# A change to a kernel

A Trainium2 kernel in raw Bass. Each change is traced through the code before it is run; then its result is given, and at the end why.

## The inputs

From the reference program:

~~~python
D_MODEL = 1024
BATCH = 1
SEQ = 512
DEPTH = 2
CHUNK = 64
LEFT_CHUNKS = 8
BAND_CHUNKS = LEFT_CHUNKS + 1
BAND_LEN = BAND_CHUNKS * CHUNK
HEAD_DIM = 64
MIX_A_WIDTH = D_MODEL // 2
MIX_B_WIDTH = D_MODEL - MIX_A_WIDTH
A_HEADS = MIX_A_WIDTH // HEAD_DIM
MAX_REL = 2 * CHUNK
SSM_GROUP = 16
SSM_GROUPS = MIX_B_WIDTH // SSM_GROUP
SSM_STATE = 64
DT_MIN = 1e-3
DT_MAX = 1e-1
C_WIDTH = D_MODEL
C_HEADS = C_WIDTH // HEAD_DIM
SB_BLOCK = 128
D_FF = -(-8 * D_MODEL // (3 * 256)) * 256
DEEPNORM_ALPHA = (2 * DEPTH) ** 0.25
DEEPNORM_BETA = (8 * DEPTH) ** -0.25
LN_EPS = 1e-5
N_EVEN = (DEPTH + 1) // 2
N_ODD = DEPTH // 2
EVEN_IN = 3 * MIX_A_WIDTH + MIX_B_WIDTH
ODD_IN = 3 * C_WIDTH
kernel_name = "hybrid_chunkattn_s5_stickbreak_deepnorm"
~~~

The reference program's inputs, by name, type and shape:

~~~text
x: float32 [1, 512, 1024]
even_w_in: float32 [1, 1024, 2048]
even_rel_bias: float32 [1, 8, 257]
ssm_lambda_re: float32 [1, 32, 64]
ssm_lambda_im: float32 [1, 32, 64]
ssm_b_re: float32 [1, 32, 64, 16]
ssm_b_im: float32 [1, 32, 64, 16]
ssm_c_re: float32 [1, 32, 16, 64]
ssm_c_im: float32 [1, 32, 16, 64]
ssm_d: float32 [1, 32, 16]
ssm_log_dt: float32 [1, 32]
ssm_glu_w: float32 [1, 512, 512]
ssm_glu_b: float32 [1, 512]
even_w_out: float32 [1, 1024, 1024]
odd_w_in: float32 [1, 1024, 3072]
odd_w_out: float32 [1, 1024, 1024]
ffn_w1: float32 [2, 1024, 2816]
ffn_w3: float32 [2, 1024, 2816]
ffn_w2: float32 [2, 2816, 1024]
ln_mix_g: float32 [2, 1024]
ln_mix_b: float32 [2, 1024]
ln_ffn_g: float32 [2, 1024]
ln_ffn_b: float32 [2, 1024]
~~~

## The kernel

This version passes the check below. Parts that the changes do not touch are left out, as marked.

~~~python
import math
from contextlib import ExitStack
import numpy as np
import concourse.bass as bass
from concourse import mybir
P = 128
D = 1024
S = 512
KT = D // P
NT = S // P
DFF = 2816
FT = DFF // P
WA = 512
AT = WA // P
HD = 64
A_HEADS = WA // HD
C_HEADS = D // HD
CHUNK = 64
MAX_REL = 2 * CHUNK
NREL = 2 * MAX_REL + 1
G, GI, PS = 32, 16, 64
PAIRS = G // 2
GQ = G // AT
PQ = PAIRS // AT
L = P // GI
NC = S // L
ALPHA = 4.0 ** 0.25
EPS = 1e-5
QSCALE = HD ** -0.5
MASKED = 1e30
WB = 1024
RAW = 3
WS = 5
TAIL = 4
LAST_TAIL = 5
PLAIN = 2
# ... lines 37 to 50 stand in the diff
F32R = mybir.dt.float32r
AX = mybir.AxisListType
TWO_PI_1 = 6.28125
TWO_PI_2 = math.floor((2 * math.pi - TWO_PI_1) * 2 ** 20) / 2 ** 20
TWO_PI_3 = float(np.float32(2 * math.pi - TWO_PI_1 - TWO_PI_2))
ROUNDER = 1.5 * 2.0 ** 23
PI_BELOW = 3.1415925
HEAD_PAIRS = C_HEADS // 2
PIECE = (((3, 0),), ((2, 0), (0, 384)), ((1, 0),))
PIECE_W = (512, 512, 256)
PIECES = 3 * HEAD_PAIRS
def build(nc, x, even_w_in, rel, lam_re, lam_im, b_re, b_im, c_re, c_im, d_skip, log_dt, glu_w, glu_b,
          even_w_out, odd_w_in, odd_w_out, w1, w3, w2, ln_mix_g, ln_mix_b, ln_ffn_g, ln_ffn_b, out):
    loads, load_of, users = [], [], []
    def block_of(src):
        users.append([len(load_of)])
        load_of.append(len(loads))
        loads.append(src)
    def feature_tile(w, c0):
        block_of(w[:, c0:c0 + P].rearrange("(k p) n -> p k n", p=P))
    def tiles_of(w, r0, c0, cols, n):
        return w[r0:r0 + n * P, c0:c0 + cols].rearrange("(k p) n -> p k n", p=P)
    def row_tiles(w, r0, c0, cols):
        block_of(tiles_of(w, r0, c0, cols, WB // cols))
    ewi, ewo = even_w_in[0], even_w_out[0]
    owi, owo = odd_w_in[0], odd_w_out[0]
    for m in range(AT):
        feature_tile(ewi, 3 * WA + m * P)
    for b in range(4):
        row_tiles(ewi, b * 2 * P, 2 * WA, WA)
    for m in range(AT):
        feature_tile(ewi, m * P)
        feature_tile(ewi, WA + m * P)
    GLU = len(load_of)
    for b in range(2):
        block_of(glu_w[0][:, b * 256:(b + 1) * 256].rearrange("(k p) n -> p k n", p=P))
    EOUT = len(load_of)
# ... lines 88 to 95 left out
    P1, P4, P2, P5, P6, P7, P3 = range(7)
    HALF0, HALF1, FULL = "half 0", "half 1", "full"
    BATCHES = JOINED // 2
    G_ORDER = [16, 17] + list(range(2 * JOINED, FREE_TILES)) + list(range(18, FT))
    G_PLAIN = len(G_ORDER)
    TAILS = (TAIL, LAST_TAIL)
    def unit_of(name):
# ... lines 103 to 107 left out
        return (P1, P2, P3, P4, P5, P6, P7)[int(name[0]) - 1], int(name[2:])
# ... lines 109 to 111 left out
    GS = 7 * BATCHES
    SUMS = ("3t", "1t", "2t", "4t"), ("1s", "3s", "N", "L")
    def ffn_blocks(layer):
# ... lines 115 to 123 left out
        for kind, part in UNITS[layer]:
# ... lines 125 to 130 left out
            elif kind == P1:
                row_tiles(w2[layer], 2 * part * P, 0, S)
            elif kind == P3:
                row_tiles(w2[layer], (JOINED + 2 * part) * P, S, S)
            elif kind in (P2, P4):
                if part not in lower_left:
                    lower_left[part] = len(loads)
                    loads.append(tiles_of(w2[layer], (JOINED + 2 * part) * P, 0, S, 2))
# ... lines 139 to 166 left out
    def landed(b):
        return w_landed[load_of[b] % RAW], 16 * (load_of[b] // RAW + 1)
# ... lines 169 to 172 left out
    def out_block(layer, kind, b):
        return out_first(layer) + UNITS[layer].index((kind, b))
# ... lines 175 to 181 left out
    def t_sum_upto(layer, name):
        return 4 * BATCHES * layer + sums_listed(layer, SUMS[0]).index(name) + 1
    def g_sum_upto(layer, name):
        return 4 * BATCHES * layer + sums_listed(layer, SUMS[1]).index(name) + 1
    def read_at(layer, p):
        return UNITS[layer].index((p, BATCHES - 1)) + READ_BEHIND[p]
    def read_before(layer, u):
        return [p for p in READS if read_at(layer, p) == u]
    def read_upto(layer, p):
        in_order = sorted(READS, key=lambda other: read_at(layer, other))
        return 2 * (len(READS) * layer + in_order.index(p) + 1)
    def half_slot(layer, s):
        return (2 * slot(FFN[layer] + PLAIN_BLOCKS) + s) % HALVES
    READS = (P1, P5, P6, P7)
    READ_BEHIND = {P1: 3, P5: WS, P6: WS, P7: WS}
    def turn_of(i, p):
        if p == P4:
            return 7 * (i + 1) - (i == SEVENS - 1)
        return 0 if (i, p) == (0, P1) else 7 * i + p - 1
    def products_upto(layer, i, p):
        return layer * PRODUCTS + turn_of(i, p) + 1
    SUM_ORDER = (P5, P7, P6, P3)
    SUM_BANK = {P5: 6, P6: 7}
    LOWER_ORDER = (P5, P6)
    PLAIN_ORDER = sorted(((i, p) for i in range(SEVENS) for p in (P1, P2, P4, P7, P3)), key=lambda ip: turn_of(*ip))
    ROUND_ORDER = sorted(((i, p) for i in range(SEVENS) for p in range(7)), key=lambda ip: turn_of(*ip))
    def sums_upto(layer, i, p):
        return 4 * (layer * SEVENS + i) + SUM_ORDER.index(p) + 1
    def sum_lowers_upto(layer, i, p):
        return 2 * (layer * SEVENS + i) + LOWER_ORDER.index(p) + 1
    def plain_lowers_upto(layer, i, p):
        return 5 * layer * SEVENS + PLAIN_ORDER.index((i, p)) + 1
    def pair_block(layer, i, row):
        return FFN[layer] + PLAIN_BLOCKS + 2 * i + row
    def tile_of(i, row):
        return PLAIN + (i + 1) // 2 * 2 + row
    ctx = ExitStack()
    with ctx:
        base = 16512
        fence = ctx.enter_context(nc.sbuf_tensor("fence", [P, (229344 - base) // 4], F32))
        at = [base]
        def put(name, shape, dt=F32, off=None):
            o = at[0] if off is None else off
            t = nc.alloc_sbuf_tensor_at(name, shape, dt, offset=o)
            size = (4 * int(np.prod(shape[1:])) + 31) // 32 * 32
            if off is None:
                at[0] += size
            return t, o + size
        def fixed(name, shape, dt=F32):
            return put(name, shape, dt)[0]
        raw = fixed("raw", [P, RAW, WB])
        whi = fixed("whi", [P, WS, WB], F32R)
        wlo = fixed("wlo", [P, WS, WB], F32R)
        x_region = at[0]
# ... lines 236 to 244 stand in the diff
        glo = fixed("glo", [P, FT, S], F32R)
        lnp = fixed("lnp", [P, 2, D])
        g_full, _ = put("g_full", [P, FT, S], F32, g_region + 4 * FT * S)
        gsh, o = put("gsh", [P, 2 * JOINED, 2 * P], F32R, g_region)
        gsl, o = put("gsl", [P, 2 * JOINED, 2 * P], F32R, o)
        assert o <= g_region + 4 * S * FREE_TILES
        thi, o = put("thi", [P, 4, KT // 2, 2 * P], F32R, g_region)
        t_full, _ = put("t_full", [P, 4, KT // 2, 2 * P], F32, o)
        tlo, o = put("tlo", [P, 4, KT // 2, 2 * P], F32R, o)
        assert o <= g_region + 4 * S * FREE_TILES
        kept_sums, o = put("kept_sums", [P, 2, 4, 2 * P], F32, g_region + 4 * S * (FT - 4))
        assert o <= g_region + 4 * S * FT
        whi_half, wlo_half = (w[:].rearrange("p s (h n) -> p (s h) n", h=2) for w in (whi, wlo))
        raw_half = raw[:].rearrange("p s (h n) -> p s h n", h=2)
        arena_end = at[0]
        ident = fixed("ident", [P, P])
        sg = fixed("sg", [P, 2, S])
        gt = fixed("gt", [P, 2, S])
        stats = fixed("stats", [P, NT, 2, 6])
        mv = fixed("mv", [P, NT, 2])
        lns = fixed("lns", [P, NT, 4])
        glub = fixed("glub", [P, AT])
        sm = fixed("sm", [P, 2, 4, 4])
        dd = fixed("dd", [P, AT, GI])
        same = fixed("same", [P, PS])
        m8 = fixed("m8", [P, PAIRS])
        half_pi = fixed("half_pi", [P, 1])
        newest = gt[:, 0, :]
        assert at[0] <= 229344
        e = [arena]
        def even(name, shape, dt=F32):
            t, e[0] = put(name, shape, dt, e[0])
            assert e[0] <= arena_end, (name, e[0] - arena_end)
            return t
        pt = even("pt", [P, 2, NT, S])
        assert e[0] == g_region
# ... lines 281 to 313 left out
        y8, _ = put("y8", [P, L, GQ // 2 * GI], F32, e[0])
        uP = even("uP", [P, L, NC])
        kept, _ = put("kept", [P, S], F32, e[0])
        bnr = even("bnr", [P, PAIRS, GI])
        bni = even("bni", [P, PAIRS, GI])
        t4 = [sg[:, i // 2, (i % 2) * 256:(i % 2 + 1) * 256] for i in range(4)]
        pl, o = put("pl", [PAIRS, 24, P], F32, g_region)
        reltab, o = put("reltab", [A_HEADS, NREL], F32, o)
        relext, o = put("relext", [A_HEADS, 5 * P], F32, o)
        dt2, o = put("dt2", [PAIRS, 2], F32, o)
        assert o <= g_region + 2 * 4 * AT * S
        cdr, o = put("cdr", [P, AT, 2, PS], F32, g_region + 2 * 4 * AT * S)
        cdi, o = put("cdi", [P, AT, 2, PS], F32, o)
        ramp, o = put("ramp", [PAIRS, PAIRS * NC], F32R, o)
        turn_hi, o = put("turn_hi", [PAIRS, 2, P], F32R, o)
        turn_lo, o = put("turn_lo", [PAIRS, 2, P], F32R, o)
        steps, o = put("steps", [PAIRS, PAIRS * NC], F32, o)
        whole, o = put("whole", [P, PAIRS * NC], F32, o)
        count_up, o = put("count_up", [PAIRS, NC], F32, o)
        assert o <= g_region + 4 * (4 * AT * S + 2 * S + 2 * S)
        yhi, o = put("yhi", [P, AT, S], F32R, y_split)
        ylo, o = put("ylo", [P, AT, S], F32R, win_at)
        assert o <= win_at + 4 * 4 * PQ * P
        ohi, o = put("ohi", [P, KT // 2, S], F32R, g_region)
        olo, o = put("olo", [P, KT // 2, S], F32R, o)
        oqk_hi, o = put("oqk_hi", [P, 2, 2, S], F32R, o)
        oqk_lo, o = put("oqk_lo", [P, 2, 2, S], F32R, o)
        ov, o = put("ov", [P, NT, D], F32, o)
        keep, o = put("keep", [P, 2, 2 * S], F32, o)
        wq, o = put("wq", [P, 2, 2 * S], F32, o)
        wT, o = put("wT", [P, 2, NT, S], F32, o)
# ... lines 345 to 387 left out
        joint_hi, joint_lo, g_sum, t_sum, part_read = (
            sem(n) for n in ("joint_hi", "joint_lo", "g_sum", "t_sum", "part_read"))
        t_landed = [sem(f"t_landed{b}") for b in range(BATCHES)]
# ... lines 391 to 430 left out
        def run_ends(runs):
            return [m for m, _, end in runs if end == KT]
# ... lines 433 to 446 left out
        def oqk_ends(n):
            return [m for m, _, end in oqk_runs(n) if end == KT]
        MAG_, AR_, AI_, F_, E_, _, TH8_, TURN8_ = range(8)
        def scratch(k):
            return ps[0:PAIRS, 6 + k // 4, k % 4 * P:(k % 4 + 1) * P]
        angles, turns = psf[:, 4 * S:4 * S + PAIRS * NC], psf[:, 0:PAIRS * NC]
        def turned_at(n, t):
            return 0 if n == 0 and t == 3 else 2 * t * S
        def piece_cols(t, w):
            return t[:, 0:2 * w].rearrange("p (h x) -> p h x", h=2)
        def z_of(n):
            return ps[:, 2 * (n % 2):2 * (n % 2) + 2, 0:PIECE_W[n % 3]]
        def segments_upto(n):
            return sum(2 * len(PIECE[i % 3]) for i in range(n))
        def turned_out_by(n):
            return (wt_act, n // 3 + 1) if n % 3 == 1 else (wt_dve, n // 3 * 2 + (1 if n % 3 == 0 else 2))
        def qk_bank(n):
            return 7 - n % 2
        def raw_of(b):
            if b < AT:
                return raw[:, raw_slot(b), :].rearrange("p (k g i) -> p k i g", k=KT, i=GI)
            return raw[:, raw_slot(b), :]
        def by_channel(w):
            return w.rearrange("p (k i g) -> p k i g", k=KT, i=GI)
        def p2p3(i):
            return ps[:, 2 * (i % 2), :]
        def p5p7(i):
            return ps[:, 2 * (i % 2) + 1, :]
        def p1p6(i):
            return ps[:, 4 + i % 2, :]
        def rows_of(i, row):
            if row == 0:
                return p2p3(i)
            return p5p7(i).rearrange("p (h n) -> p h n", h=2)[:, ::-1]
        def gates_of(row):
            return sg[:, row, :] if row == 0 else sg[:, row, :].rearrange("p (h n) -> p h n", h=2)
        def kept_of(i, part, parts=1):
            return kept_sums[:, i % 2, part:part + parts, :].rearrange("p h n -> p (h n)")
        def own_sum(p):
            return gt[:, p == P3, :]
        def raw_part(b, part):
# ... lines 488 to 494 stand in the diff
            if kind in (P5, P6, P7, P4):
                return pair_sum(kind, b).rearrange("p k n -> p (k n)")
            return raw_of(out_first(layer) + u)
        def g_part(kind, b):
            if kind == P5:
                return gt[:, b % 2, :].rearrange("p (k n) -> p k n", k=2)
            k0 = 2 * b + (JOINED if kind in (P2, P4) else 0)
            return g_full[:, k0:k0 + 2, 2 * P * (kind in (P7, P4)):2 * P * (kind in (P7, P4)) + 2 * P]
        def joint_part(t, layer, kind, b):
            e = 2 * JOINT[layer].index((kind, b)) % (2 * JOINED)
            return t[:, e:e + 2, :]
        def out_banks(kind):
            return {P1: (5, 7), P6: (5, 7), P7: (5, 7), P5: (1, 3), P3: (1, 3), P4: (4, 6), P2: (0, 2)}[kind]
        block = ctx.enter_context(nc.Block())
        @block.sync
        def _(sp_):
            eng = nc.sync
            issued = [0]
            def weights_upto(n):
                while issued[0] < len(loads) and users[issued[0]][0] < n:
                    r = issued[0]
                    b = users[r][0]
                    last = users[r - RAW][-1] if r >= RAW else -1
                    if last >= 0 and not paired(last):
                        sp_.wait_ge(w_lo, ordinary(last + 1))
                        for layer in range(2):
# ... lines 521 to 527 stand in the diff
                        layer = passed(last)
                        i, row = divmod(last - FFN[layer] - PLAIN_BLOCKS, 2)
                        sp_.wait_ge(w_sum, sums_upto(layer, i, SUM_ORDER[-1]))
                        sp_.wait_ge(plain_lo, plain_lowers_upto(layer, i, P4 if row else P2))
                    src = loads[r]
                    dst = raw[:, r % RAW, :].rearrange("p (k n) -> p k n", k=src.shape[1])
                    eng.dma_start(dst, src).then_inc(w_landed[r % RAW], 16)
                    issued[0] += 1
                    for layer in range(2):
                        if out_first(layer) <= b < out_end(layer):
                            kind, part = UNITS[layer][b - out_first(layer)]
                            if kind == P1:
                                load_right(layer, part)
            def load_right(layer, b):
                sp_.wait_ge(half_used, products_upto(layer, SEVENS - 1, P1 if b < 2 else P3))
                for k0, store in ((JOINED + 2 * b, t3), (2 * b, t1)):
                    eng.dma_start(store[:, 2 * b:2 * b + 2, :], tiles_of(w2[layer], k0 * P, S, S, 2)).then_inc(t_landed[b], 16)
            xt = x[0].rearrange("(t p) d -> t p d", p=P)
            eng.dma_start(pl[:, 7, :], lam_re[0].rearrange("(a b) p -> a (b p)", b=2)).then_inc(lam_landed, 16)
            eng.dma_start(pl[:, 8, :], lam_im[0].rearrange("(a b) p -> a (b p)", b=2)).then_inc(lam_landed, 16)
            eng.dma_start(dt2[:], log_dt[0].rearrange("(a b) -> a b", b=2)).then_inc(lam_landed, 16)
            eng.dma_start(h[:, 0, :], xt[0]).then_inc(x_landed[0], 16)
            eng.dma_start(h[:, 1, :], xt[1]).then_inc(x_landed[1], 16)
            weights_upto(1)
            for t in range(2, NT):
                eng.dma_start(h[:, t, :], xt[t]).then_inc(x_landed[t], 16)
            weights_upto(3)
            weights_upto(4)
            eng.dma_start(bnr[:], b_re[0].rearrange("(a b) p i -> (b p) a i", b=2)).then_inc(b_landed, 16)
            eng.dma_start(bni[:], b_im[0].rearrange("(a b) p i -> (b p) a i", b=2)).then_inc(b_landed, 16)
            for dst, src in ((cdr, c_re), (cdi, c_im)):
                for dup in range(2):
                    eng.dma_start(dst[:, :, dup, :], src[0].rearrange("(t g) j p -> (g j) t p", g=GQ)).then_inc(
                        c_landed, 16)
            weights_upto(5)
            eng.dma_start(reltab[:], rel[0]).then_inc(rel_landed, 16)
            eng.dma_start(glub[:], glu_b[0].rearrange("(t p) -> p t", p=P), allow_slow_non_contiguous=True).then_inc(glub_landed, 16)
# ... lines 565 to 570 left out
            def store_u(q):
                sp_.wait_ge(proj_out, q + 1)
                eng.dma_start(turned_rows(u_dram, q), uP[:]).then_inc(u_stored, 16)
            def load_u(q):
                sp_.wait_ge(u_stored, 16 * (q + 1))
                if q >= 2:
                    sp_.wait_ge(*ssm_made(q - 2, 7))
                eng.dma_start(u8[:, q % 2].rearrange("p g c -> p (g c)"), u_dram[q]).then_inc(u_landed[q], 16)
            def load_bias(p):
                if p >= 2:
                    sp_.wait_ge(s_biased, segments_upto(3 * (p - 1)))
# ... lines 582 to 584 left out
            def store_kernels(q):
                sp_.wait_ge(gk_ready, q + 1)
                eng.dma_start(gk_dram[q], gk[:].rearrange("p t j -> p (t j)")).then_inc(gk_stored, 16)
            def load_toep(q):
                sp_.wait_ge(gk_stored, 16 * (q + 1))
                if q:
                    sp_.wait_ge(*ssm_made(q - 1, 7))
                else:
                    sp_.wait_ge(const_ready, 4)
# ... lines 594 to 605 left out
            sp_.wait_ge(relext_ready, 2)
            eng.dma_start(rel_dram, relext[:]).then_inc(rel_stored, 16)
            weights_upto(10)
            sp_.wait_ge(rel_stored, 16)
# ... lines 610 to 634 left out
            sp_.wait_ge(pv_done, A_PAIRS)
            sp_.wait_ge(ssm_done, STEPS * AT)
            sp_.wait_ge(cx_ready, 4 * AT)
            sp_.wait_ge(xs_ready, 2 * AT)
            sp_.wait_ge(ao_out, 1)
# ... lines 640 to 643 left out
            for n, upto in ((1, OV + WS), (2, FFN[1] + WS), (3, NBLK)):
                sp_.wait_ge(h_ready, (NT - 1) * n)
                sp_.wait_ge(h_last, n)
# ... lines 647 to 649 left out
            for t in range(NT - 1):
                sp_.wait_ge(h_ready, 3 * (NT - 1) + t + 1)
                eng.dma_start(ot[t], h[:, t, :]).then_inc(out_stored, 16)
            for c in range(2):
                sp_.wait_ge(h_last, 4 + c)
                cols = slice(c * S, (c + 1) * S)
                eng.dma_start(ot[NT - 1][:, cols], h[:, NT - 1, cols]).then_inc(out_stored, 16)
            sp_.wait_ge(out_stored, 16 * (NT + 1))
        @block.gpsimd
        def _(pool):
# ... lines 660 to 698 left out
            def sum_of_products(o_, a, b, c, d, op, signal, value):
                n = int(np.prod(o_.shape[1:]))
                t0, t1 = (gt[:, k, 0:n].rearrange("p (a b c) -> p a b c", b=o_.shape[2], c=GI) for k in range(2))
                eng.tensor_tensor(t0, a, b, ALU.mult).then_inc(pool_self, 1)
                own[0] += 1
                link(eng.tensor_tensor(t1, c, d, ALU.mult))
                eng.tensor_tensor(o_, t0, t1, op).then_inc(signal, 1)
# ... lines 706 to 730 left out
            first_lower(1)
            split[0] = 1
            lower_upto(6)
            pool.wait_ge(tables_ready, 1)
            build_out(0, 0)
            lower_upto(7)
            build_out(0, 1)
            lower_upto(10)
            build_in(1)
            lower_upto(11)
            build_out(1, 0)
            lower_upto(12)
            build_out(1, 1)
            build_in(2)
            lower_upto(13)
            build_out(2, 0)
            lower_upto(14)
            build_out(2, 1)
            build_in(3)
            lower_upto(15)
            build_out(3, 0)
            lower_upto(16)
            build_out(3, 1)
            def norm(n, f):
                lower_upto(f + 2)
            def plain_lowers(layer):
                lower_upto(FFN[layer] + PLAIN_BLOCKS)
                for i, p in PLAIN_ORDER:
                    pool.wait_ge(half_hi, products_upto(layer, i, p))
                    at_ = half_slot(layer, turn_of(i, p))
                    full = own_sum(p) if p in (P7, P3) else raw_part(pair_block(layer, i, p == P4), p != P1)
                    eng.tensor_tensor(wlo_half[:, at_, :], full, whi_half[:, at_, :].bitcast(F32), ALU.subtract).then_inc(plain_lo, 1)
                split[0] = out_first(layer)
                lower_upto(out_first(layer) + FIRST_UNITS)
                split[0] = out_end(layer)
            norm(0, FFN[0])
# ... lines 767 to 772 stand in the diff
                              pattern=[[-1, S]], channel_multiplier=1).then_inc(newest_ready, 1)
            pool.wait_ge(w_lo, ordinary(out_end(0)))
            norm(1, OV)
            lower_upto(OQK + LEAD + 4)
            for n in range(PIECES):
                for m in oqk_ends(n):
                    lower_upto(min(OQK + m + WS + 1, OOUT + WS))
            lower_upto(OOUT + WS)
            norm(2, FFN[1])
            plain_lowers(1)
            norm(3, NBLK)
        @block.scalar
        def _(act):
            eng = nc.scalar
            rounded = [0]
            own = [0]
            def slot_free(b):
                if b >= WS and paired(b - WS):
                    layer = passed(b) - 1
                    act.wait_ge(half_used, layer * PRODUCTS + min(
                        PRODUCTS, 2 * (PRODUCT_SLOTS + b - FFN[layer] - 2 * FT + 1) - HALVES))
                elif b >= WS:
                    act.wait_ge(w_used, ordinary(b - WS + 1))
            def upper_upto(n):
                while rounded[0] <= min(n, NBLK - 1):
                    b = rounded[0]
                    act.wait_ge(*landed(b))
                    slot_free(b)
                    hi = whi[:, slot(b), :]
                    eng.copy(by_channel(hi) if b < AT else hi, raw_of(b)).then_inc(w_hi, 1)
                    rounded[0] += 1
            def link(ins):
                own[0] += 1
                ins.then_inc(act_self, 1)
                act.wait_ge(act_self, own[0])
            def first_upper(half):
                if half == 0:
# ... lines 810 to 973 left out
            def glu_gate(m):
# ... lines 975 to 980 left out
                eng.activation(sg[:, m % 2, :], ps[:, GLU_BANK[m], :], ACT.Sigmoid,
# ... lines 982 to 1010 left out
            def ffn(layer):
# ... lines 1012 to 1016 left out
                def plain_gate(m):
# ... lines 1018 to 1021 left out
                    eng.activation(sg[:, m % 2, :], ps[:, 2 * (m % 2), :], ACT.Silu).then_inc(silu_ready, 1)
                def half_upper(s):
# ... lines 1024 to 1030 left out
                    if p in SUM_ORDER:
                        act.wait_ge(w_sum, sums_upto(layer, i, {P5: P6, P6: P3}.get(p, p)))
                        src = ps[:, SUM_BANK[p], :] if p in SUM_BANK else own_sum(p)
                    else:
                        b_ = pair_block(layer, i, p == P4)
                        act.wait_ge(*landed(b_))
                        src = raw_part(b_, p != P1)
                    eng.copy(whi_half[:, half_slot(layer, s), :], src).then_inc(half_hi, 1)
                def keep_p1(i):
                    g = layer * SEVENS + i
                    act.wait_ge(half_used, products_upto(layer, i, P1))
# ... lines 1042 to 1055 left out
                def joint_upper(kind, b):
                    e = JOINT[layer].index((kind, b))
                    if e < JOINED:
                        act.wait_ge(half_used, (layer + 1) * PRODUCTS)
                    else:
                        act.wait_ge(w_used, ordinary(out_block(layer, *JOINT[layer][e - JOINED]) + 1))
                    if kind in (P5, P6, P7, P3):
                        act.wait_ge(g_sum, g_sum_upto(layer, {P5: "1s", P6: "N", P7: "3s", P3: "L"}[kind] + str(b)))
# ... lines 1064 to 1066 left out
                    if kind == P1:
# ... lines 1068 to 1070 left out
                def out_upper(u):
                    kind, part = UNITS[layer][u]
                    b_ = out_first(layer) + u
                    if kind in (P5, P6, P7, P4):
                        act.wait_ge(t_sum, t_sum_upto(layer, {P5: "1t", P6: "2t", P7: "3t", P4: "4t"}[kind] + str(part)))
                    else:
                        act.wait_ge(*landed(b_))
# ... lines 1078 to 1169 left out
            def pair_out(j):
# ... lines 1171 to 1173 left out
                eng.copy(sg[:, j % 2, :], ps[:, 7, :]).then_inc(o_out, 1)
            def mix_upper(j):
# ... lines 1176 to 1178 left out
                eng.copy((ohi if j < EARLY_K else xhi)[:, j, :], sg[:, j % 2, :]).then_inc(omix_hi, 1)
# ... lines 1180 to 1204 left out
        def _(dve):
# ... lines 1206 to 1342 left out
            def first_in(o_, a, b, c, d, op):
                sh = (P, PQ, L, GI)
                t0, t1 = (t.rearrange("p (a l i) -> p a l i", a=PQ, i=GI) for t in (ps[:, 7, :], sg[:, 0, :]))
                count(tt(t0, a[:, 0:PQ].unsqueeze(2).broadcast_to(sh), b[:, 0:PQ, 0:L].unsqueeze(3).broadcast_to(sh),
                         ALU.mult))
                link(tt(t1, c[:, 0:PQ].unsqueeze(2).broadcast_to(sh), d[:, 0:PQ, 0:L].unsqueeze(3).broadcast_to(sh),
                        ALU.mult))
                tt(o_, t0, t1, op).then_inc(wn_ready, 1)
# ... lines 1351 to 1467 left out
            def gated(m):
# ... lines 1469 to 1471 left out
                tt(gt[:, m % 2, :], yT[:, m].rearrange("p t c -> p (t c)"), sg[:, m % 2, :],
# ... lines 1473 to 1528 left out
            def ffn(layer):
# ... lines 1530 to 1538 left out
                def x_sums():
                    half = KT // 2
                    def t_sum(j, a, b, op):
                        return tt(t_of(j), a, b, op)
                    dve.wait_ge(x_ready, NT * (2 * layer + 2))
                    count(t_sum(0, late(0), early(xhi, 0), ALU.subtract))
                    count(t_sum(2, late(half), later(xhi, 0), ALU.subtract))
                    settle()
                    t_sum(0, t_of(0), early(xlo, 0), ALU.subtract).then_inc(x_sum, 1)
                    t_sum(2, t_of(2), later(xlo, 0), ALU.subtract).then_inc(x_sum, 1)
                    dve.wait_ge(x_sum, 4 * layer + 1)
                    t_sum(1, late(half), t_of(0), ALU.subtract).then_inc(x_sum, 1)
                    dve.wait_ge(x_sum, 4 * layer + 3)
                    link(t_sum(3, early(xhi, half), t_of(1), ALU.subtract))
                    t_sum(3, t_of(3), early(xlo, half), ALU.add).then_inc(x_sum, 1)
# ... lines 1554 to 1556 left out
                def plain_g(m):
                    dve.wait_ge(silu_ready, layer * FT + m + 1)
                    dve.wait_ge(w_used, ordinary(f + 2 * m + 2))
                    tt(g_full[:, m, :], ps[:, 2 * (m % 2) + 1, :], sg[:, m % 2, :], ALU.mult).then_inc(g_ready, 1)
                def row_sum(i, p):
# ... lines 1562 to 1568 left out
                    if p == P5:
                        for b_ in b:
                            dve.wait_ge(*landed(b_))
                        a_, c_, op = raw_part(b[1], 0), raw_part(b[1], 1), ALU.add
                    if p == P7:
                        a_, c_, op = raw_part(b[0], 0), raw_part(b[1], 0), ALU.subtract
                    if p == P6:
                        dve.wait_ge(w_sum, sums_upto(layer, i, P5))
                        a_, c_, op = ps[:, SUM_BANK[P5], :], raw_part(b[0], 0), ALU.subtract
# ... lines 1578 to 1593 left out
                def middle_sum(i):
                    g = layer * SEVENS + i
                    dve.wait_ge(half_used, products_upto(layer, i, P7))
# ... lines 1597 to 1610 left out
                def row_g(i, row):
                    m = tile_of(i, row)
                    dve.wait_ge(row_full, 2 * (layer * SEVENS + i) + row + 1)
                    dve.wait_ge(silu_ready, layer * FT + m + 1)
                    out_ = g_full[:, m, :] if row == 0 else g_full[:, m, :].rearrange("p (h n) -> p h n", h=2)
                    tt(out_, rows_of(i, row), gates_of(row), ALU.mult).then_inc(g_ready, 1)
                def g_lower(j):
                    m = G_ORDER[j]
                    dve.wait_ge(g_hi, plain_upto(layer, j))
                    tt(glo[:, m, :], g_full[:, m, :], ghi[:, m, :].bitcast(F32), ALU.subtract).then_inc(g_lo, 1)
                def joint_lower(kind, b):
                    dve.wait_ge(joint_hi, joint_upto(layer, kind, b))
                    lo, hi = (joint_part(t, layer, kind, b) for t in (gsl, gsh))
                    if kind == P1:
                        eng.scalar_tensor_tensor(out=lo, in0=g_part(kind, b), scalar=-1.0, in1=hi.bitcast(F32),
                                                 op0=ALU.mult, op1=ALU.subtract).then_inc(joint_lo, 1)
                    else:
                        tt(lo, g_part(kind, b), hi.bitcast(F32), ALU.subtract).then_inc(joint_lo, 1)
                def g_lowers(u):
                    kind, part = UNITS[layer][u]
                    if kind in (HALF0, FULL):
                        for j in part:
                            g_lower(j)
                    elif kind != HALF1:
                        joint_lower(kind, part)
                def out_lower(u):
                    b_ = out_first(layer) + u
                    dve.wait_ge(w_hi, ordinary(b_ + 1))
                    tt(wlo[:, slot(b_), :], out_source(layer, u), whi[:, slot(b_), :].bitcast(F32), ALU.subtract).then_inc(w_lo, 1)
                def left_g(b, half):
                    return g_full[:, 2 * b:2 * b + 2, half * 2 * P:(half + 1) * 2 * P]
                def right_g(b, half):
                    return g_full[:, JOINED + 2 * b:JOINED + 2 * b + 2, half * 2 * P:(half + 1) * 2 * P]
                def g_sums(name, b):
                    s1 = g_part(P5, b)
                    if name == "1s":
# ... lines 1647 to 1652 stand in the diff
                        tt(left_g(b, 1), left_g(b, 1), left_g(b, 0), ALU.subtract).then_inc(g_sum, 1)
                    if name == "N":
                        dve.wait_ge(g_sum, g_sum_upto(layer, f"1s{b}"))
                        tt(left_g(b, 0), left_g(b, 0), s1, ALU.subtract).then_inc(g_sum, 1)
                    if name == "L":
                        dve.wait_ge(g_sum, g_sum_upto(layer, f"N{b}"))
# ... lines 1659 to 1664 stand in the diff
                    if name == "1t":
                        tt(pair_sum(P5, b), pair_sum(P5, b), upper, ALU.add).then_inc(t_sum, 1)
                    if name == "2t":
                        dve.wait_ge(half_used, products_upto(layer, SEVENS - 1, P3))
                        dve.wait_ge(t_sum, t_sum_upto(layer, f"3t{b}"))
                        tt(pair_sum(P6, b), pair_sum(P7, b), upper, ALU.add).then_inc(t_sum, 1)
                    if name == "4t":
                        b_ = out_block(layer, P4, b)
                        dve.wait_ge(*landed(b_))
                        dve.wait_ge(t_sum, t_sum_upto(layer, f"2t{b}"))
                        tt(pair_sum(P4, b), pair_sum(P6, b), raw[:, raw_slot(b_), :].rearrange("p (k n) -> p k n", k=2),
                           ALU.add).then_inc(t_sum, 1)
                def sums(names):
                    for name in names.split():
                        if name[:-1] in SUMS[0]:
                            t_sums(name[:-1], int(name[-1]))
                        else:
                            g_sums(name[:-1], int(name[-1]))
                def read_part(p):
                    dve.wait_ge(w_used, ordinary(out_block(layer, p, BATCHES - 1) + 1))
                    rows, half = {P1: (0, 0), P6: (0, 1), P7: (2, 0), P5: (2, 1)}[p]
                    for i, bank in enumerate(out_banks(p)):
                        into = h[:, rows + i, half * S:(half + 1) * S]
                        eng.scalar_tensor_tensor(out=into, in0=into, scalar=ALPHA, in1=ps[:, bank, :], op0=ALU.mult,
                                                 op1=ALU.subtract if p in (P1, P7) else ALU.add).then_inc(part_read, 1)
                x_sums()
                plain_g(0)
                for p in SUM_ORDER:
                    row_sum(0, p)
                t_lower(0)
                t_lower(1)
                sum_lower(0, P5)
                sum_lower(0, P6)
                t_lower(2)
                t_lower(3)
                plain_g(1)
                for p in SUM_ORDER:
                    row_sum(1, p)
                for i in range(SEVENS):
# ... lines 1704 to 1706 left out
                    sum_lower(i + 1, P5)
# ... lines 1708 to 1712 left out
                    row_sum(i + 2, P5)
                    row_sum(i + 2, P7)
# ... lines 1715 to 1769 left out
            def mix_lower(j):
                dve.wait_ge(omix_hi, j + 1)
                hi, lo = (ohi, olo) if j < EARLY_K else (xhi, xlo)
                tt(lo[:, j, :], sg[:, j % 2, :], hi[:, j, :].bitcast(F32), ALU.subtract).then_inc(omix, 1)
# ... lines 1774 to 1806 left out
        def _(pe):
# ... lines 1808 to 1904 left out
            for _ in range(WARM):
# ... lines 1906 to 2127 left out
            def ffn(layer):
# ... lines 2129 to 2147 left out
                def seventh(i, p):
# ... lines 2149 to 2153 left out
                    t = {P5: 0, P6: 1, P7: 2, P4: 3}.get(p)
# ... lines 2155 to 2157 left out
                    if p == P1 and i < 2:
                        pe.wait_ge(x_sum, 4 * layer + 3)
                    if p == P1 and g >= 2:
                        pe.wait_ge(base_ready, g - 1)
                    if p in (P2, P5):
                        row = p == P5
# ... lines 2164 to 2173 left out
                    half = p in (P6, P7, P3, P4)
                    o_ = (p1p6 if p in (P1, P6) else p2p3 if p in (P2, P3) else p5p7)(i)[:, half * 2 * P:(half + 1) * 2 * P]
                    at_ = half_slot(layer, s)
                    wh, wl = (w[:, at_, :].rearrange("p (k n) -> p k n", n=P) for w in (whi_half, wlo_half))
                    for k in range(KT // 2):
                        if t is not None:
                            x_h, x_l = thi[:, t, k, :], tlo[:, t, k, :]
                        else:
                            k_, cols = (k, slice(0, 2 * P)) if p == P1 else (k + KT // 2, slice(0, 2 * P)) if p == P2 else (
                                k + KT // 2, slice(2 * P, 4 * P))
                            x_h, x_l = xhi[:, k_, cols], xlo[:, k_, cols]
                        mm = three(o_, wh[:, k], wl[:, k], x_h, x_l, k == 0, k == KT // 2 - 1)
                    mm.then_inc(half_used, 1)
                for i in range(SEVENS):
                    seventh(i, P1)
                    if i:
                        seventh(i - 1, P4)
                    for p in (P2, P5, P6, P7, P3):
                        seventh(i, p)
                seventh(SEVENS - 1, P4)
                units, first = UNITS[layer], out_first(layer)
                def ready(u):
                    pe.wait_ge(g_lo, plain_upto(layer, units[u][1][-1]))
                def joint(u):
                    kind, part = units[u]
                    pe.wait_ge(w_lo, ordinary(first + u + 1))
                    pe.wait_ge(joint_lo, joint_upto(layer, kind, part))
                    if kind in (P6, P3, P7):
                        pe.wait_ge(part_read, read_upto(layer, {P6: P1, P3: P5, P7: P6}[kind]))
                    begins = kind in (P1, P5) and part == 0
                    hi, lo = (joint_part(t, layer, kind, part) for t in (gsh, gsl))
                    for k in range(2):
                        w = slice(k * S, (k + 1) * S)
                        for i, bank in enumerate(out_banks(kind)):
                            c = slice(i * P, (i + 1) * P)
                            mm = three_wide(ps[:, bank, :], hi[:, k, c], lo[:, k, c], whi[:, slot(first + u), w],
                                            wlo[:, slot(first + u), w], begins and k == 0,
                                            kind in READS and part == BATCHES - 1 and k == 1)
                    mm.then_inc(w_used, 1)
                def plain_half(u):
                    kind, part = units[u]
                    half = kind == HALF1
# ... lines 2216 to 2222 stand in the diff
                        for r, j in enumerate(part):
                            w = slice(r * S, (r + 1) * S)
                            for t in ts:
                                c = slice(t * P, (t + 1) * P)
                                mm = three_wide(ps[:, 2 * t + half, :], ghi[:, G_ORDER[j], c], glo[:, G_ORDER[j], c],
                                                whi[:, slot(first + u), w], wlo[:, slot(first + u), w],
                                                u == 0 and r == 0, False)
                    mm.then_inc(w_used, 1)
# ... lines 2231 to 2237 stand in the diff
                for u in range(len(units) - TAILS[layer]):
                    kind = units[u][0]
                    if kind in (HALF0, HALF1):
                        plain_half(u)
                    elif kind == FULL:
                        plain_full(u)
                    else:
                        joint(u)
                place = {u: G_ORDER[units[u][1][0]] for u in range(len(units) - TAILS[layer], len(units))}
                last_blocks(first, len(units), TAILS[layer], ghi, glo, 2 * layer + 1, ready, place)
            ffn(0)
            def v_part(k):
                def run(half):
                    if half == 0:
                        pe.wait_ge(w_lo, ordinary(OV + k + 1))
                    for t in (2 * half, 2 * half + 1):
                        mm = token_rows(OV + k, k, 0, D, xhi, xlo, t, 2 * t, 2, k == 0, k == KT - 1)
                    if half:
                        mm.then_inc(w_used, 1)
                return run
            overlapped(2, [v_part(k) for k in range(KT // 2)])
            for k in range(KT // 2, KT - 1):
                for half in range(2):
                    v_part(k)(half)
            pe.wait_ge(w_lo, ordinary(OV + KT))
            for i, t in enumerate(OV_ORDER):
                token_rows(OV + KT - 1, KT - 1, 0, D, xhi, xlo, t, 2 * t, 2, False, True).then_inc(
                    w_used if i == NT - 1 else ov_done, 1)
            def oqk(n, k0=0, k1=KT):
                b = OQK + n
                if k0 == 0:
                    if n > 1:
                        pe.wait_ge(qk_out, n - 1)
                        if n % 2 == 0 and n >= 6:
                            pe.wait_ge(o_out, n // 2 - 2)
                    else:
                        pe.wait_ge(ov_out, 1)
# ... lines 2275 to 2344 left out
            for n in range(-1, PIECES + 1):
                runs = oqk_runs(n)
                if n == -1:
                    m, _, end = runs.pop(0)
# ... lines 2349 to 2409 left out
~~~

## The check

Each version is built for the chip and then run in the instruction-level simulator with its race detector on. The run must end, and the outputs must be finite and agree with the reference within bounds. A version can fail by a data race, a semaphore race, a deadlock, NaN or inf, wrong values, a read of memory that it has not written, or a refusal by the build. The simulator fills memory that was never written with NaN and refuses most reads of bytes that still belong to an earlier tile.

## Change 1, to the kernel above

~~~diff
--- before.py
+++ after.py
@@ -37,14 +37,16 @@
 HALVES = 2 * WS
 FIRST_UNITS = 3
 WARM = 8
-JOINED = 4
+JOINED = 6
 OUT_ORDER = (
-    "A0 A1 1b0 1b1 5b0 A2 5b1 6b0 6b1 A3 4b0 2b0 A4 7b0 7b1 4b1 2b1 B0 3b0 B1 3b1 B2 B3 B4",
-    "A0 A1 1b0 1b1 5b0 A2 5b1 6b0 6b1 A3 4b0 2b0 7b0 7b1 4b1 2b1 B0 3b0 B1 3b1 B2 B3 F8")
+    "A0 A1 1b0 A2 1b1 1b2 5b0 2b0 5b1 6b0 2b1 6b1 6b2 2b2 4b0 5b2 7b0 7b1 7b2 4b1 3b0 4b2 B1 B0 B2 3b1 3b2",
+    "A0 A1 1b0 1b1 5b0 2b0 1b2 2b1 6b0 5b1 4b0 6b1 6b2 2b2 4b1 5b2 7b0 7b1 7b2 4b2 3b0 3b1 B1 F4 3b2 B0")
 EARLY_SUMS, FIRST_SUMS = "1s0 1s1", "3t0 1t0 2t0"
 SUMS_BEHIND = (
-    {5: "3t1 1t1 2t1 3s0 N0 3s1 N1", 7: "4t0 L0", 8: "L1", 12: "4t1"},
-    {5: "3t1 1t1 2t1 3s0 N0 3s1 N1", 7: "4t0 L0", 8: "L1", 12: "4t1"})
+    {2: "3s0 3s1", 3: "3t1", 4: "1t1 2t1", 5: "N0 3t2 2t2", 8: "N1 1s2", 9: "3s2 N2", 10: "1t2", 12: "4t0", 16: "4t1",
+     17: "4t2", 18: "L0", 21: "L1", 25: "L2"},
+    {2: "3s0 3s1 3t1", 3: "N1", 4: "1t1 2t1 3t2", 6: "N0", 7: "1s2", 8: "3s2", 9: "4t0 N2", 10: "2t2", 13: "4t1 1t2",
+     15: "L0", 17: "4t2", 19: "L1", 21: "L2"})
 ALU = mybir.AluOpType
 ACT = mybir.ActivationFunctionType
 F32 = mybir.dt.float32
@@ -236,9 +238,10 @@
         xhi = fixed("xhi", [P, KT, S], F32R)
         xlo = fixed("xlo", [P, KT, S], F32R)
         arena = at[0]
-        t1, _ = put("t1", [P, JOINED, S], F32, x_region)
-        t3, _ = put("t3", [P, JOINED, S], F32, x_region + 4 * S * KT)
-        t2, _ = put("t2", [P, JOINED, S], F32, x_region + 4 * S * JOINED)
+        t1, o = put("t1", [P, JOINED, S], F32, x_region)
+        t2a, _ = put("t2a", [P, 2, S], F32, o)
+        t3, o = put("t3", [P, JOINED, S], F32, x_region + 4 * S * KT)
+        t2b, _ = put("t2b", [P, 2, S], F32, o)
         h = fixed("h", [P, NT, D])
         g_region = at[0]
         ghi = fixed("ghi", [P, FT, S], F32R)
@@ -488,7 +491,7 @@
             return raw_half[:, raw_slot(b), part, :]
         def pair_sum(kind, b):
             if kind in (P6, P4):
-                return t2[:, 2 * b:2 * b + 2, :]
+                return (t2a, t2b, sg)[b][:]
             return (t1 if kind == P5 else t3)[:, 2 * b:2 * b + 2, :]
         def out_source(layer, u):
             kind, b = UNITS[layer][u]
@@ -521,7 +524,7 @@
                             if out_first(layer) <= last < out_end(layer):
                                 kind, part = UNITS[layer][last - out_first(layer)]
                                 if kind == P1:
-                                    sp_.wait_ge(t_sum, t_sum_upto(layer, f"2t{part}"))
+                                    sp_.wait_ge(t_sum, max(t_sum_upto(layer, f"{n}t{part}") for n in (1, 2)))
                                 if kind in (P2, P4):
                                     sp_.wait_ge(t_sum, t_sum_upto(layer, f"4t{part}"))
                     if last >= 0 and paired(last):
@@ -767,6 +770,7 @@
             plain_lowers(0)
             pool.wait_ge(g_ready, FT)
             pool.wait_ge(joint_lo, max(joint_upto(0, P5, b) for b in range(BATCHES)))
+            pool.wait_ge(g_sum, max(g_sum_upto(0, f"N{b}") for b in range(BATCHES)))
             eng.memset(newest, 1.0).then_inc(const_zero, 1)
             pool.wait_ge(const_zero, 3)
             eng.affine_select(out=newest, in_=newest, compare_op=ALU.is_equal, fill=0.0, base=S - P - 1,
@@ -1647,6 +1651,7 @@
                         dve.wait_ge(plain_lo, plain_lowers_upto(layer, SEVENS - 1, P3))
                         if b >= 2:
                             dve.wait_ge(joint_lo, joint_upto(layer, P5, b - 2))
+                            dve.wait_ge(g_sum, g_sum_upto(layer, f"N{b - 2}"))
                         dve.wait_ge(g_ready, layer * FT + FREE_TILES)
                         tt(s1, left_g(b, 1), right_g(b, 1), ALU.subtract).then_inc(g_sum, 1)
                     if name == "3s":
@@ -1659,6 +1664,8 @@
                         tt(left_g(b, 0), right_g(b, 0), left_g(b, 0), ALU.subtract).then_inc(g_sum, 1)
                 def t_sums(name, b):
                     upper = raw[:, raw_slot(out_block(layer, P1, b)), :].rearrange("p (k n) -> p k n", k=2)
+                    if name in ("1t", "2t"):
+                        dve.wait_ge(*landed(out_block(layer, P1, b)))
                     if name == "3t":
                         dve.wait_ge(t_landed[b], 32 * (layer + 1))
                         tt(pair_sum(P7, b), pair_sum(P7, b), pair_sum(P5, b), ALU.add).then_inc(t_sum, 1)
@@ -2216,7 +2223,7 @@
                     pe.wait_ge(w_lo, ordinary(first + u + 1))
                     ready(u)
                     if half:
-                        pe.wait_ge(part_read, read_upto(layer, P7))
+                        pe.wait_ge(part_read, max(read_upto(layer, p) for p in (P5, P7)))
                     for ts in ((2, 3), (0, 1)):
                         if u == 0 and ts == (0, 1):
                             pe.wait_ge(g_ready, (layer + 1) * FT)
@@ -2231,7 +2238,7 @@
                 def plain_full(u):
                     pe.wait_ge(w_lo, ordinary(first + u + 1))
                     ready(u)
-                    pe.wait_ge(part_read, read_upto(layer, P7))
+                    pe.wait_ge(part_read, max(read_upto(layer, p) for p in (P5, P7)))
                     for t in range(NT):
                         mm = token_rows(first + u, G_ORDER[units[u][1][0]], 0, D, ghi, glo, t, 2 * t, 2, False, False)
                     mm.then_inc(w_used, 1)
~~~

### Trace

1. The diff, in order.
 - `JOINED` 4 to 6, so `BATCHES` is 3 and `G_ORDER` changes. `OUT_ORDER` and `SUMS_BEHIND` are rewritten.
 - `t1` and `t3` grow to 6 tiles. `t2` is split into `t2a` and `t2b`.
 - `pair_sum` takes `t2a`, `t2b`, `sg` for P6 and P4.
 - SP's reuse of a P1 raw slot waits for the later of 1t and 2t.
 - Pool waits for every N before the `newest` memset in `gt[:,0]`.
 - `1s` with b>=2 also waits for N of b-2.
 - 1t and 2t wait for the P1 load.
 - PE's half 1 and full units wait for the later of the P5 and P7 reads.

2. Space. A tile of 512 fp32 is 2048 bytes. `xhi` is 16384 bytes; `t1` is 12288 and `t2a` 4096, ending exactly at `x_region+16384`. `t3` and `t2b` fill `xlo` the same way. `gsh` and `gsl` are [12,256] each, 12288 bytes, together 24576. `thi` plus `tlo` (aliasing `t_full`) are 32768, so their assertion needs FREE_TILES of at least 16, which covers the 24576. Ghi tile 12 starts at 24576, exactly where `gsl` ends, and `G_ORDER` uses no tile below 12. Each fits its region.

3. Coverage. With FREE_TILES 16, `G_ORDER` is [16,17,12,13,14,15,18,19,20,21], ten tiles. Layer 0 has A0-A2 and B0-B2 (6 tiles) plus tail 4, total 10. Layer 1 has A0, A1, B0, B1 and F4 (5) plus tail 5, total 10. The joined names number 21 in both, three parts of seven kinds. Lists have 27 and 26 units.

4. Are loads into `t1`/`t3` too early? `load_right` waits for the last P1 for b<2, destinations k=0..3, which late P2 and P3 do not read (`k + KT // 2`). For b=2 it waits for the last P3, destinations k=4,5. `2t` waits for P3 before writing k=6,7. P4 reads `thi`/`tlo`. Ordered.

5. Can `2t2` hit `sg` while a gate is live? It runs after layer 0's step 5 and layer 1's step 10. `out_lower(5)` waits for `w_hi` of unit 5. ACT's `slot_free` makes that wait for `w_used` of unit 0. PE's unit 0 waits for `g_ready` at `(layer+1)*FT` before banks of t=0,1. So all gate products have read `sg`, and their silus have finished. Later, `4t2` (17 in both) overwrites `sg` after `out_lower` of 6b2 (12), which itself followed ACT's read through `w_hi`. 4b2 is unit 21 and 19. This closes for the printed accesses.

6. `t2a`: 4t0 at 12 after 6b0 at 9; layer 1, 4t0 at 9 after 6b0 at 8. `t2b`: 4t1 at 16 after 6b1 at 11; layer 1, 13 after 11. The consumers 4b0 and 4b1 are units 14 and 19, and 10 and 14. Each `4t` waits for 2t's count, covering the same-engine read after write.

7. Left sums. 3t must precede 1t because 1t changes `t1` in place: 3t1 at 3, 1t1 at 4; 3t2 at 5, 1t2 at 10. Layer 1 has 2/4 and 4/13. P5 b2 is unit 15 in both, later than 1t2.

8. G sums. P1 must use `left_g(b,0)` before N changes it. Layer 0: P1 units 2,4,5 against N at 5,8,9. Layer 1: 2,3,6 against 6,3,9. For layer 1's N1 at 3, `joint_lower` of 1b1 is also step 3; the sums are named behind the unit, and the loop body is left out. The 3s names precede N everywhere. L runs at 18,21,25 and 15,19,21, after 6b0-6b2 at 9,11,12 and 8,11,12.

9. `1s2` reuses `gt[:,0]`. Joint_lo of P5 b0 is step 6 (layer 1: 4) and N0 is step 5 (6); `1s2` is 8 (7). Both are waited for explicitly and stand earlier, so neither deadlocks. Pool's memset waits for all P5 lowers and all N, hence all readers of `gt[:,0]`.

10. Raw slots, three deep. Layer 0 loads: A0,A1,1b0,A2,1b1,1b2,2b0,2b1,2b2,3b0,B1,B0,B2,3b1,3b2. 1b2 reuses 1b0's slot after 1t0/2t0, in `FIRST_SUMS`. 2b2 (unit 13) reuses 1b2's after 1t2 at 10, earlier than 13. 3b0 (20) follows 4b0 (14); B1 (22) follows 4b1 (19); B0 (23) follows 4b2 (21). Layer 1: 2b1 (7) follows 1t1/2t1 at 4; 2b2 (13) follows 4b0 (10); 3b0 (20) follows 1t2 at 13; B1 (22) follows 4b2 (19). Does the new `landed` wait close a cycle? 3t2 at layer 0's step 5 needs `load_right(2)`, issued after 1b2's load, needing only unit 2 and the first sums. No cycle.

11. Joint slots. Position e waits for e-6, matching `2*index % 12`. In layer 0, 7b0 is e=13 and waits for 2b1, unit 10; 3b0 is e=17 and waits for 4b0, unit 14. All are earlier on PE.

12. PSUM reads. Layer 0 `read_at`: P1 8, P6 17, P5 20, P7 23. Layer 1: 9, 17, 20, 23. Layer 0's 6b0 (9) waits for P1; between, units 6-8 write banks 1,3 and 0,2. Layer 1's 6b0 (8) waits for a read at step 9: unit 9 needs only slot 4 and joint 1b1, already used. 7b0 (16) waits for step 17, which needs slot 12. 3b0 (20) waits for step 20, needing slot 15. B1 (22) waits for step 23, needing slot 18. All satisfiable. The Trainium skill's PSUM page says a synchronised read of a partial sum is allowed, and engines must not share a bank concurrently; writers of 5,7 and 1,3 are held until the read counts. The group start stays on P1 b0, P5 b0 and unit 0; b2 is last for every read kind.

13. A narrow distance remains: layer 0's L2 stands behind 25 and feeds unit 26. If ACT prepared 26's joint part before 25's weights, there would be a cycle. That loop is left out. The passing order had distance 1 for 1t1 (5) to 5b1 (6), but on t sums; the printed lines show no such look-ahead.

14. `sg` after the FFN: `pair_out` writes it only much later; the norm's lines are left out. Unit 21's lower precedes the final tail.

15. Weighing: the riskiest new access is `2t2` into `sg`, closed by `pe.wait_ge(g_ready, (layer + 1) * FT)` through unit 0's `w_used` and `slot_free`. No printed line shows a fault; the remaining doubt is the hidden loop order around L2. The forecast is a pass.

Verdict before the run: it passes the check (chance of passing: 79 in 100).

### Result

The version passed the check. It also gave the right result on a Trainium2 chip.

## Why change 1 passed

A near version failed with a data race:

~~~text
RaceCondition: Single-core race (core 0)
READ(raw_49) without proper synchronization with prior op WRITE(raw_49) that updates w_landed0 to 432, but this READ only waited on w_landed0 >= 416. The prior op is SDMA packets on HWDGE queue of SP (qSPDynamicHW) engines 0,1,2,3,4,5,6,7,8,9,10,11,12,13,14,15 (#164 on engine 0).
Prior Instruction I-460 :  SP DMACopy wait:S[t_sum]>=7 out=[dt.float32@raw_49_set:[[3072, 128], [512, 2], [1, 512]]] in=[dt.float32@in_ffn_w2_set+1310720:[[1024, 128], [131072, 2], [1, 512]]] queue=qSPDynamicHW mode=Copy oob_is_err=True cce_op=AluOpType.bypass single_packet=False ant_dge_precooked=True  update:S[w_landed0]+=16
[cut]
~~~

From that version to this one (the hunks that bear on the fault; 3 others are left out):

~~~diff
--- before.py
+++ after.py
@@ -40,12 +40,12 @@
 JOINED = 6
 OUT_ORDER = (
-    "A0 A1 1b0 1b1 A2 1b2 5b0 6b0 2b0 2b1 2b2 6b1 5b1 6b2 4b0 4b1 5b2 7b0 7b1 7b2 4b2 3b0 3b1 B1 B2 B0 3b2",
-    "A0 A1 1b0 1b1 5b0 1b2 2b0 6b0 2b1 5b1 5b2 6b1 6b2 4b0 4b1 2b2 7b0 7b1 7b2 4b2 3b0 3b1 B1 B0 F4 3b2")
+    "A0 A1 1b0 A2 1b1 1b2 5b0 2b0 5b1 6b0 2b1 6b1 6b2 2b2 4b0 5b2 7b0 7b1 7b2 4b1 3b0 4b2 B1 B0 B2 3b1 3b2",
+    "A0 A1 1b0 1b1 5b0 2b0 1b2 2b1 6b0 5b1 4b0 6b1 6b2 2b2 4b1 5b2 7b0 7b1 7b2 4b2 3b0 3b1 B1 F4 3b2 B0")
 EARLY_SUMS, FIRST_SUMS = "1s0 1s1", "3t0 1t0 2t0"
 SUMS_BEHIND = (
-    {2: "3s0", 3: "N0", 4: "3t1 2t1 3t2 2t2", 6: "1s2", 7: "3s2 N2", 8: "1t2", 9: "3s1 N1", 10: "1t1", 13: "4t0 4t1",
-     16: "L1", 18: "4t2", 20: "L0", 21: "L2"},
-    {2: "3s1", 3: "3t1", 4: "1t1", 5: "3s0 N0 2t1", 7: "1s2 3t2", 9: "N1 1t2 2t2", 10: "3s2 N2", 11: "4t0", 12: "4t1",
-     17: "4t2", 19: "L0 L1", 21: "L2"})
+    {2: "3s0 3s1", 3: "3t1", 4: "1t1 2t1", 5: "N0 3t2 2t2", 8: "N1 1s2", 9: "3s2 N2", 10: "1t2", 12: "4t0", 16: "4t1",
+     17: "4t2", 18: "L0", 21: "L1", 25: "L2"},
+    {2: "3s0 3s1 3t1", 3: "N1", 4: "1t1 2t1 3t2", 6: "N0", 7: "1s2", 8: "3s2", 9: "4t0 N2", 10: "2t2", 13: "4t1 1t2",
+     15: "L0", 17: "4t2", 19: "L1", 21: "L2"})
 ALU = mybir.AluOpType
 ACT = mybir.ActivationFunctionType
@@ -525,5 +525,5 @@
                                 kind, part = UNITS[layer][last - out_first(layer)]
                                 if kind == P1:
-                                    sp_.wait_ge(t_sum, t_sum_upto(layer, f"2t{part}"))
+                                    sp_.wait_ge(t_sum, max(t_sum_upto(layer, f"{n}t{part}") for n in (1, 2)))
                                 if kind in (P2, P4):
                                     sp_.wait_ge(t_sum, t_sum_upto(layer, f"4t{part}"))
~~~

The closest place is the raw slot of block `1b2`. Both `1t2` and `2t2` read it as `upper`, and the load three places later overwrites it. The rule comes from the code and the message: a reload must wait for every reader of the slot.

In the near version, layer 0 listed t sums as 3t0, 1t0, 2t0, 3t1, 2t1, 3t2, 2t2, then 1t2. SP waited only for `2t{part}`, which is `S[t_sum]>=7`, as the message prints. Source offset 1310720 is row 1280, `(JOINED + 2 * part) * P` with part 2, so I-460 is the shared load for `2b2`/`4b2`. It is load 8 of the layer; `1b2` is load 5, the same slot. It could overwrite `upper` before the eighth sum. The message does not name the reader; `1t2` is likely, since 416 is one landing before 432.

This version still puts `2t2` (behind unit 5) ahead of `1t2` (behind unit 10). The reload now waits for `max(t_sum_upto(layer, f"{n}t{part}") for n in (1, 2))`, which is 9 in layer 0 and covers both. Layer 1 also has 2t2 (10) before 1t2 (13), with `3b0` reloading the slot. The new order alone with the old wait was not run; by the code it leaves the same gap.

The trace in hindsight. The step that decided it is 10: it follows the slot to "2b2 (unit 13) reuses 1b2's after 1t2 at 10". It gives positions only; it never quotes the `max` wait that makes the reload obey them, nor notes that 2t2 comes first. Step 15 ranked the `sg` write highest instead. Steps 3, 8, 12, 13 and 14 rest partly on left-out lines: `FREE_TILES`, the unit loops, the norm. The pass settles step 13's doubt about L2 behind unit 25 feeding unit 26, as far as this run goes.

To carry over. When the order of sums is rearranged in a ring of load slots, list every sum that reads a slot and check that the reload's semaphore value covers the last of them, not one named sum.
